# A change to a kernel

A Trainium2 kernel in raw Bass. Each change is traced through the code before it is run; then its result is given, and at the end why.

## The inputs

From the reference program:

~~~python
D_MODEL = 1024
BATCH = 1
SEQ = 256
DEPTH = 1
MIX_WIDTH = D_MODEL
PLE_DIM = 256
DA_WIDTH = MIX_WIDTH // 2
DA_HEADS = 4
DA_V_DIM = DA_WIDTH // DA_HEADS
DA_HEAD_DIM = DA_V_DIM // 2
ROT_DIM = DA_HEAD_DIM // 4
ROPE_THETA = 500000.0
Q_BLOCK = 128
HG_WIDTH = MIX_WIDTH - DA_WIDTH
HG_HEADS = 4
HG_KEY_DIM = HG_WIDTH // HG_HEADS
HG_VAL_DIM = HG_WIDTH // HG_HEADS
CHUNK = 64
D_FF = 2816
CONV_WIDTH = 3
EPS = 1e-6
IN_SPLIT_SIZES = (
    DA_HEADS * 2 * DA_HEAD_DIM,
    DA_HEADS * 2 * DA_HEAD_DIM,
    DA_HEADS * DA_V_DIM,
    HG_HEADS * HG_KEY_DIM,
    HG_HEADS * HG_KEY_DIM,
    HG_HEADS * HG_KEY_DIM,
    HG_HEADS * HG_VAL_DIM,
    HG_HEADS * HG_VAL_DIM,
)
IN_COLS = sum(IN_SPLIT_SIZES)
IN_SPLIT_POINTS = tuple(int(c) for c in np.cumsum(IN_SPLIT_SIZES)[:-1])
HEAD_DIM = 64
FOX_HEADS = 8
DSA_HEADS = 8
IDX_HEADS = 8
IDX_DIM = 32
TOPK_MAX = 256
ROPE_FRACTION = 4
N_SUBLAYERS = 3
NORM_EPS = 1e-6
FOX_WIDTH = FOX_HEADS * HEAD_DIM
def setup_inputs(seed=0):
    out = dict(first_inputs(seed))
    for name, value in second_inputs(seed + 1).items():
        if name != "x":
            out[name + "_2"] = value
    return out
def setup_inputs(seed=0):
    import zlib
    import numpy as np
    out = dict(_drawn_inputs(seed))
    spreads = {}
    factors = {'lam_q1': 8.0,
     'lam_k2': 2.871,
     'hg_lb_gamma': 3.599,
     'hg_norm_g': 2.838,
     'ffn_conv_b': 5.91,
     'norm_ple_g': 7.328,
     'ada_b_2': 3.561,
     'norm_g_2': 4.03,
     'fox_f_bias_2': 64.0,
     'fox_qk_g_2': 8.0,
     'dsa_qk_g_2': 8.0}
    for name, (base, spread) in spreads.items():
        noise = np.random.default_rng([zlib.crc32(name.encode()), seed]).standard_normal(out[name].shape)
        drawn = base * np.exp(spread * noise) if base else spread * noise
        out[name] = jnp.asarray(drawn.astype(out[name].dtype))
    for name, factor in factors.items():
        out[name] = (out[name] * factor).astype(out[name].dtype)
    return out
~~~

## The kernel

This version passes the check below. Parts that the changes do not touch are left out, as marked.

~~~python
from contextlib import ExitStack
import numpy as np
import concourse.bass as bass
from concourse import mybir
ALU = mybir.AluOpType
ACT = mybir.ActivationFunctionType
F32 = mybir.dt.float32
F32R = mybir.dt.float32r
I32 = mybir.dt.int32
BF16 = mybir.dt.bfloat16
AXX = mybir.AxisListType.X
P = 128
S = 256
TT = S // P
D = 1024
KT = D // P
FF = 2816
FSTEP = FF // 256
# ... lines 19 to 29 left out
IN1, OUT1, FFN1, PLE, PGATE = 0, 16, 20, 53, 54
FFN2, IN2, BRANCH, OUT2, FFN3, CHUNKS = 58, 91, 110, 114, 118, 151
RING = 3
IN1_COLS = [("zf", 2048), ("zf", 2304), ("zb", 2560), ("zb", 2816), ("hq", 1536), ("hq", 1792), ("g", 3584), ("g", 3840),
# ... lines 34 to 57 left out
        at += n
    return out, at
COL_A, NROW_A = offsets(ROWS_A)
COL_B, NROW_B = offsets(ROWS_B)
# ... lines 62 to 69 stand in the diff
    p = np.arange(P)
    def part(name):
        at = CONST_AT[name]
        return out[:, at:at + dict(CONST)[name]]
    part("ident")[p, p] = 1.0
    part("mean64")[:, :] = (p[:, None] // 64 == p[None, :] // 64) / 64.0
    part("causal")[:, P:] = np.where(p[None, :] <= p[:, None], 0.0, BIG)
# ... lines 77 to 92 left out
def two_blocks(nc, A, out):
    with ExitStack() as ctx:
# ... lines 95 to 99 left out
        def sem(name):
            if name not in sems:
                sems[name] = ctx.enter_context(nc.semaphore(name))
            return sems[name]
        raw = [sb(f"raw{r}", [2048]) for r in range(RING)]
        whi = [sb(f"whi{r}", [2048], F32R) for r in range(RING)]
        wlo = [sb(f"wlo{r}", [2048], F32R) for r in range(RING)]
        adacc = sb("adacc", [512])
        xT = sb("xT", [KT, S])
        hh = sb("hh", [KT, S], F32R)
        hl = sb("hl", [KT, S], F32R)
# ... lines 111 to 114 left out
        con = sb("con", [CONST_N])
# ... lines 116 to 120 left out
        small = sb("small", [64])
        gain0 = sb("gain0", [8])
# ... lines 123 to 128 left out
        SCR = 14400
# ... lines 130 to 133 left out
        def region(start=0):
            at = [start]
            def take(*shape):
                n = int(np.prod(shape))
                v = scr[:, at[0]:at[0] + n]
                at[0] += n
                assert at[0] <= SCR, at[0]
                if len(shape) == 2:
                    return v.rearrange("p (a b) -> p a b", b=shape[1])
                if len(shape) == 3:
                    return v.rearrange("p (a b c) -> p a b c", b=shape[1], c=shape[2])
                if len(shape) == 4:
                    return v.rearrange("p (a b c d) -> p a b c d", b=shape[1], c=shape[2], d=shape[3])
                return v
            return take
        psA = ps("psA", [4, 512])
        psX = ps("psX", [4, 512])
        psW = psX[:, 0:3, :]
# ... lines 152 to 155 left out
        accv = psA[:, :, :].rearrange("p a (b c) -> p (a b) c", b=2)
# ... lines 157 to 161 left out
        ident = cst("ident")
        mean64 = cst("mean64")
# ... lines 164 to 167 left out
        eps, zero, one, nlam = (small[:, i:i + 1] for i in range(4))
        eps2 = small[:, 5:6]
        halfpi = small[:, 4:5]
        tiny = small[:, 6:7]
        omlb, lb = small[:, 8:16], small[:, 16:24]
        subg = small[:, 24:25]
        foxg_q, dsag_q = small[:, 25:26], small[:, 26:27]
# ... lines 175 to 184 stand in the diff
        lamr = take(4, 64)
        lamp = take(2, 64)
        rowsG = take(P)
        take = region()
        ang, kr, red = take(3, S), take(3, S), take(3, S)
        take = region()
# ... lines 191 to 209 left out
        take = region()
# ... lines 211 to 220 left out
        take = region()
# ... lines 222 to 243 left out
        def chunk_src(w, c0, cols=256):
            return w.rearrange("(k p) n -> p k n", p=P)[:, :, c0:c0 + cols]
        def kview(buf, k):
            return buf[:, :].rearrange("p (k n) -> p k n", k=k)
        @block.sync
        def _(sp):
            def load(b, srcs, i=0):
                if b >= RING:
                    sp.wait_ge(sem("lo_ready"), b - 2 + 3 * i)
                for n, (dst, src) in enumerate(srcs):
                    sp.dma_start(dst, src).then_inc(sem(f"raw{b % 3}"), 16)
            def cols(b, w, c0):
                return [(kview(raw[b % 3], KT), chunk_src(w, c0))]
            def rows2(b, w, r0):
                rows = slice(r0, r0 + 256) if isinstance(r0, int) else bass.ds(r0, 256)
                return [(kview(raw[b % 3], 2), w[rows, :].rearrange("(k p) n -> p k n", p=P))]
            def coldyn(b, w, c0):
                if isinstance(c0, int):
# ... lines 262 to 269 stand in the diff
                "norm_mix": A["norm_mix_g"][0].rearrange("(k p) -> k p", p=P),
                "norm_ffn": A["norm_ffn_g"][0].rearrange("(k p) -> k p", p=P),
                "norm_ple": A["norm_ple_g"][0].rearrange("(k p) -> k p", p=P),
                "final": A["final_norm_g"].rearrange("(k p) -> k p", p=P),
                "subln": A["da_subln_g"], "hgnorm": A["hg_norm_g"],
                "ada_b": A["ada_b_2"][0].rearrange("(k p) -> k p", p=P),
# ... lines 276 to 279 left out
            sp.dma_start(rowsG[0:8, :], rows["norm_mix"]).then_inc(sem("gain_loaded"), 16)
            load(0, cols(0, A["w_in"][0], IN1_COLS[0][1]))
            load(1, cols(1, A["w_in"][0], IN1_COLS[1][1]))
            for table, at, dst in ((ROWS_A, COL_A, rowsA), (ROWS_B, COL_B, rowsB)):
                for name, cnt in table:
                    if name in rows:
                        sp.dma_start(dst[at[name]:at[name] + cnt, :], rows[name]).then_inc(small_load, 16)
            for name, key in (("foxg", "fox_qk_g_2"), ("dsag", "dsa_qk_g_2")):
# ... lines 288 to 303 stand in the diff
                    load(j, [(kview(raw[j % 3], 4), A["w_in"][0].rearrange("(k p) n -> p k n", p=P)[:, 4 * half:4 * half + 4, c0:c0 + 512])])
                else:
                    load(j, cols(j, A["w_in"][0], c0))
            for j in range(4):
                load(OUT1 + j, cols(OUT1 + j, A["w_out"][0], 256 * j))
            adaw = A["ada_w_2"][0].rearrange("(k p) n -> p k n", p=P)
            def ada(u, tile, r=0, cols=256, k0=0, ks=KT):
                if not (isinstance(u, int) and u == 0):
                    sp.wait_ge(sem(f"ada{r}_used"), u)
                c0 = P * tile
                c = slice(c0, c0 + cols) if isinstance(c0, int) else bass.ds(c0, cols)
                sp.dma_start(kview(adar[r], ks), adaw[:, k0:k0 + ks, c]).then_inc(sem(f"ada{r}_loaded"), 16)
# ... lines 316 to 321 left out
            def ffn(b, w1, w3, w2, piece, peel):
                load(b, cols(b, w1, 0))
                load(b + 1, cols(b + 1, w3, 0))
                if b == FFN1:
                    sp.wait_ge(sem("x_ready"), X_OUT1 + 1)
                    ada_unit(0)
                if peel > 1:
                    sp.wait_ge(sem("x_ready"), X_OUT2 + 1)
# ... lines 330 to 377 left out
            for g in range(4):
                t, half = g // 2, slice(512 * (g % 2), 512 * (g % 2) + 512)
                sp.wait_ge(sem("out_ready"), g + 1)
                sp.dma_start(o_v[:, t, half], xrow[:, t, half]).then_inc(sem("stored"), 16)
            sp.wait_ge(sem("stored"), 64)
# ... lines 383 to 387 left out
        def _(pool):
            pool.wait_ge(sem(f"raw{HI_POOL % 3}"), raw_count(HI_POOL))
            nc.gpsimd.tensor_copy(whi[HI_POOL % 3][:, :], raw[HI_POOL % 3][:, :]).then_inc(sem("hi_pool"), 1)
        @block.scalar
        def _(act):
            a_ = nc.scalar
            def hi(b, i=0):
                if isinstance(i, int) and b + 3 * i >= CHUNKS:
                    return
                assert b != HI_POOL
                act.wait_ge(sem(f"raw{b % 3}"), raw_count(b, i))
                if b >= RING:
                    act.wait_ge(sem("wt_used"), b - 2 + 3 * i)
                a_.copy(whi[b % 3][:, :], raw[b % 3][:, :]).then_inc(sem("hi_ready"), 1)
            def squares(m, ks, need):
                for k in ks:
                    act.wait_ge(sem("x_ready"), need(k))
                    a_.activation((nb2 if m == 3 else nb)[:, k, :], xT[:, k, :], ACT.Square).then_inc(sem("sq_ready"), 1)
            def need_pairs(at):
                return lambda k: at + (k // 2 + 1 if k < 7 else 5)
            def norm(m, need, shift, meanwhile=None, first=0):
                if m != 1 and m != 5:
                    a_.preload_act_table_set("natural_log_exp_and_others")
# ... lines 411 to 425 stand in the diff
                    act.wait_ge(sem("mean1_ready"), 1)
                    a_.activation(rootv[:, :], psS[:, 0:S], ACT.Ln, bias=eps).then_inc(sem("final_ln"), 1)
                    act.wait_ge(sem("final_ln"), 1)
                    a_.activation(rootv[:, :], rootv[:, :], ACT.Exp, scale=-0.5).then_inc(sem("final_ready"), 1)
            def level_exp(n):
# ... lines 431 to 437 stand in the diff
            act.wait_ge(sem("p_tr"), 1)
            a_.copy(pTh[:, :, :], psA[:, 3, :].rearrange("p (k s) -> p k s", k=2)).then_inc(sem("p_hi"), 1)
            def log_f(heads):
                act.wait_ge(sem("sg_ready"), heads[-1] // 4 * 2 + 2)
                act.wait_ge(sem("lb_ready"), 1)
                for d in heads:
                    a_.activation(lf[:, d, :], lf[:, d, :], ACT.Ln, bias=lb[:, d:d + 1],
                                  scale=omlb[:, d:d + 1]).then_inc(sem("lf_ready"), 1)
# ... lines 446 to 452 left out
            def log_keys(heads):
                act.wait_ge(sem("ksum_ready"), heads[-1] // 4 + 1)
                for d in heads:
                    a_.activation(kin[:, d, :], kin[:, d, :], ACT.Ln, bias=tiny, scale=omlb[:, d:d + 1]).then_inc(sem("lnk_ready"), 1)
            for j, (what, c0) in enumerate(IN1_COLS[:BESIDE1]):
# ... lines 458 to 466 left out
                if j != 12:
                    act.wait_ge(sem("wt_used"), IN1 + j + 1)
                if what in ("zf", "zb"):
                    d = (4 if what == "zb" else 0) + half
                    a_.activation(lf[:, d:d + 2, :], two, ACT.Sigmoid).then_inc(sem("sg_ready"), 1)
                    a_.activation(kin[:, d:d + 2, :], two, ACT.Sigmoid, scale=-1.0).then_inc(sem("in1_read_act"), 1)
                elif what == "g":
                    a_.copy(gT[:, half:half + 2, :], two).then_inc(sem("in1_read_act"), 1)
                elif what == "hq":
                    a_.copy(hqT[:, half:half + 2, :], two).then_inc(sem("in1_read_act"), 1)
                elif what == "dq":
                    act.wait_ge(sem("act_set"), 3)
                    a_.activation(qT[:, half:half + 2, :], two, ACT.Copy, scale=0.125).then_inc(sem("in1_read_act"), 1)
                elif what == "dk":
                    a_.copy(kT[:, half:half + 2, :], two).then_inc(sem("in1_read_act"), 1)
# ... lines 482 to 487 stand in the diff
                    log_f(range(4))
                    log_f(range(4, 8))
                    hi(IN1 + 7)
                    log_keys(range(4))
                    log_keys(range(4, 8))
                if j == 7:
# ... lines 494 to 504 left out
                    a_.activation(trig[:, :, 0, :], kr, ACT.Sin, bias=halfpi, scale=-1.0).then_inc(sem("act_set"), 1)
                    act.wait_ge(sem("lam_ready"), 2)
                    a_.preload_act_table_set("natural_log_exp_and_others")
                    a_.activation(lamt[:, 2:4], lamt[:, 0:2], ACT.Exp).then_inc(sem("lam_exp"), 1)
# ... lines 509 to 511 left out
            def norm_square(tag, half, count):
                act.wait_ge(sem(tag[1]), count)
                a_.activation(hn_sq[:, 2 * half:2 * half + 2, :], hg_src[half], ACT.Square).then_inc(sem(f"{tag[0]}_sq"), 1)
            def norm_root(tag, mean_bank):
                for half in range(2):
                    act.wait_ge(sem(f"{tag}_mean"), half + 1)
                    a_.activation(hn_rt[:, 2 * half:2 * half + 2, :], mean_bank(half).rearrange("p (a s) -> p a s", a=2),
                                  ACT.Ln, bias=eps).then_inc(sem(f"{tag}_ln"), 1)
                for half in range(2):
                    act.wait_ge(sem(f"{tag}_ln"), half + 1)
                    v = hn_rt[:, 2 * half:2 * half + 2, :]
                    a_.activation(v, v, ACT.Exp, scale=-0.5).then_inc(sem(f"{tag}_root"), 1)
            def norm_hi(tag, step):
                for half in range(2):
                    act.wait_ge(sem(f"{tag}_of"), half + 1)
                    at = step + 2 * half
                    a_.copy(oh[:, at:at + 2, :], hn_of[:, 2 * half:2 * half + 2, :]).then_inc(sem(f"{tag}_ohi"), 1)
            def da_exp(n):
# ... lines 530 to 532 left out
                for m in range(2):
                    a_.activation(da_p[n % 3][:, m, :], psX[:, 2 + n % 2, 256 * m:256 * m + 256], ACT.Exp,
                                  bias=da_s[:, 2 * n + m:2 * n + m + 1], scale=1.0,
                                  accum_out=da_s[:, 32 + 2 * n + m:33 + 2 * n + m]).then_inc(sem("da_exp"), 1)
# ... lines 537 to 546 left out
            act.wait_ge(sem("wt_used"), IN1 + 16)
            for t in range(2):
                a_.copy(dvt[:, t, :], psX[:, t, :]).then_inc(sem("in1_read_act"), 1)
# ... lines 550 to 573 left out
            def gate_rows():
                for half in range(2):
                    act.wait_ge(sem("gate_rows"), half + 1)
                    a_.copy(grow[:, 512 * half:512 * half + 512], psX[:, 2 + half, :]).then_inc(sem("gate_rows_set"), 1)
# ... lines 578 to 582 left out
                        act.wait_ge(sem("wt_used"), b + 3 * i + (1 if isinstance(i, int) and i == 0 else 0))
# ... lines 584 to 599 left out
                    act.wait_ge(sem("wt_used"), b + 5 + 3 * i)
# ... lines 601 to 621 left out
                    act.wait_ge(sem("x_ready"), X_PGATE + j - 1)
# ... lines 623 to 627 left out
                act.wait_ge(sem("wt_used"), PGATE + j + 1)
# ... lines 629 to 646 left out
                act.wait_ge(sem("wt_used"), IN2 + j + 1)
# ... lines 648 to 684 left out
            def head_exp(tag, h):
                for qt in range(2):
# ... lines 687 to 690 left out
                    a_.activation(v, v, ACT.Exp, bias=m_s[:, 32 + c:33 + c], scale=1.0,
                                  accum_out=m_s[:, 64 + c:65 + c]).then_inc(sem(f"{tag}_exp"), 1)
# ... lines 693 to 703 left out
            def relu_dots(i):
# ... lines 705 to 707 left out
                a_.activation(relu[i], psS[:, 0:512], ACT.Relu, scale=32 ** -0.5).then_inc(sem("ix_relu"), 1)
# ... lines 709 to 754 left out
            for c in range(2):
# ... lines 756 to 758 left out
                for t in range(2):
                    act.wait_ge(sem("mg_ready"), 2 * c + t + 1)
                    k = 4 * c + 2 * t
                    a_.copy(hh[:, k:k + 2, :], mg).then_inc(sem("mg_hi"), 1)
# ... lines 763 to 769 left out
            for t in range(TT):
                a_.copy(xrow[:, t, :], psA[:, 2 * t:2 * t + 2, :].rearrange("p a b -> p (a b)")).then_inc(sem("x_rows_set"), 1)
            ffn(FFN3, 2, gate_rows)
        @block.vector
        def _(dve):
# ... lines 775 to 780 left out
            def lo(b, i=0):
                if isinstance(i, int) and b + 3 * i >= CHUNKS:
                    return
                if b == HI_POOL:
                    dve.wait_ge(sem("hi_pool"), 1)
                else:
                    dve.wait_ge(sem("hi_ready"), b + 3 * i + (1 if b < HI_POOL else 0))
                v_.tensor_tensor(wlo[b % 3][:, :], raw[b % 3][:, :], whi[b % 3][:, :].bitcast(F32),
                                 ALU.subtract).then_inc(sem("lo_ready"), 1)
            def modulation(pieces, c0, c1):
                dve.wait_ge(sem("ada_fold"), pieces)
                link(v_.tensor_tensor(modT[:, c0:c1], psS[:, 256 + c0:256 + c1], colB("ada_b", c0, c1 - c0), ALU.add))
            def gains(s):
# ... lines 794 to 804 stand in the diff
                    v_.scalar_tensor_tensor(hh[:, 0, :], xT[:, 0, :], gain(0), rstd[:, :],
                                            ALU.mult, ALU.mult).then_inc(sem("hhi_ready"), 1)
                for k in range(KT):
                    v_.scalar_tensor_tensor(nb[:, k, :], xT[:, k, :], gain(k), rstd[:, :],
                                            ALU.mult, ALU.mult).then_inc(sem("hs_ready"), 1)
                if between:
                    between()
                for k in range(KT):
                    low(k)
# ... lines 814 to 816 left out
            v_.memset(zero, 0.0)
            v_.memset(zeros[:, :], 0.0)
            v_.memset(one, 1.0)
            v_.memset(eps2, EPS * EPS)
# ... lines 821 to 834 stand in the diff
            dve.wait_ge(sem("cols_ready"), 1)
            v_.tensor_scalar(subg, colA("subln"), 1.0 - LAMBDA_INIT, None, ALU.mult)
            gm = colB("gamma", 0, 16).rearrange("p (z l h) -> p z l h", z=2, l=2)
            ge = gex.rearrange("p (z l h) -> p z l h", z=2, l=2)
            mx = small[:, 8:16].rearrange("p (z h) -> p z h", z=2)
            link(v_.tensor_tensor(mx, gm[:, :, 0, :], gm[:, :, 1, :], ALU.max))
            v_.tensor_tensor(ge[:, :, 0, :], gm[:, :, 0, :], mx, ALU.subtract)
            v_.tensor_tensor(ge[:, :, 1, :], gm[:, :, 1, :], mx, ALU.subtract).then_inc(sem("gam_ready"), 1)
# ... lines 843 to 851 left out
            v_.tensor_tensor(pTl[:, :, :], psA[:, 3, :].rearrange("p (k s) -> p k s", k=2), pTh[:, :, :].bitcast(F32),
                             ALU.subtract).then_inc(sem("p_lo"), 1)
            def angles(part):
                magic = 12582912.0
                c1 = 6.28125
# ... lines 857 to 864 stand in the diff
                    v_.tensor_scalar(ang[:, 0:2, :], ang[:, 0:2, :], freq[:, 0:1], None, ALU.mult)
                    link(v_.tensor_scalar(ang[:, 2, :], ang[:, 2, :], freq[:, 1:2], None, ALU.mult))
                elif part == 1:
                    link(v_.tensor_scalar(kr, ang, float(1 / (2 * np.pi)), magic, ALU.mult, ALU.add))
                    link(v_.tensor_scalar(kr, kr, -magic, None, ALU.add))
                elif part == 2:
# ... lines 871 to 883 left out
            def diffs(n):
# ... lines 885 to 908 left out
                v_.tensor_tensor(k[:, :, :, H:B], bk[:, :, :, H:B], mb, ALU.subtract).then_inc(sem("lev_diff"), 1)
# ... lines 910 to 949 left out
            for j, (what, c0) in enumerate(IN1_COLS[:BESIDE1]):
                if j != 5:
                    lo(IN1 + j + 2)
                half = (j % 2) * 2
                if j < 3:
# ... lines 955 to 960 stand in the diff
                    v_.memset(E[:, :, :, 0:1], 0.0)
                    dve.wait_ge(sem("in1_read_act"), 2)
                    dve.wait_ge(sem("lb_ready"), 1)
# ... lines 964 to 973 left out
                if j == 4:
# ... lines 975 to 981 left out
                    v_.tensor_tensor(kf, Ef[:, :, :, 1:129], kf, ALU.subtract)
                    lo(IN1 + 7)
                    dve.wait_ge(sem("lnk_ready"), 8)
                    link(v_.tensor_tensor(kb, Eb[:, :, :, 0:128], kb, ALU.add))
# ... lines 986 to 991 stand in the diff
                if j in LEVEL_AT:
                    level(LEVEL_AT.index(j))
            def da_max(n):
# ... lines 995 to 1015 left out
            def norm_lo(tag, half, step):
                dve.wait_ge(sem(f"{tag}_ohi"), half + 1)
                at = step + 2 * half
                v_.tensor_tensor(ol[:, at:at + 2, :], hn_of[:, 2 * half:2 * half + 2, :], oh[:, at:at + 2, :].bitcast(F32),
                                 ALU.subtract).then_inc(sem(f"{tag}_olo"), 1)
# ... lines 1021 to 1050 left out
                norm_lo("da", half, 0)
            for j in range(4):
                if j:
                    lo(OUT1 + j + 2)
# ... lines 1055 to 1060 stand in the diff
            dve.wait_ge(sem("wt_used"), OUT1 + 4)
            v_.tensor_tensor(xT[:, 7, :], xT[:, 7, :], psW[:, 1, 0:S], ALU.add).then_inc(sem("x_ready"), 1)
            upp = psW[:, 1, :].rearrange("p (a s) -> p a s", a=2)
            def conv(f, nb_, i, first):
                dve.wait_ge(sem("wt_used"), nb_ + 1 + 3 * i)
                gatep = psW[:, 2 if first and isinstance(i, int) and i == 0 else 0, :].rearrange("p (a s) -> p a s", a=2)
# ... lines 1067 to 1078 left out
            def ada_piece(u, r=0, ks=KT, group=None):
                dve.wait_ge(sem(f"ada{r}_loaded"), 16 * (group if r else u) + 16)
# ... lines 1081 to 1101 left out
            def hidden(f, nb_, i, first):
                dve.wait_ge(sem("wt_used"), nb_ + 1 + 3 * i)
# ... lines 1104 to 1107 left out
            def hidden_lo(f, i, first, q=0):
                dve.wait_ge(sem("fhi_ready"), FSTEP * f + 1 + i + first)
                dve.wait_ge(sem("actf_ready"), FSTEP * f + 1 + i + first)
                v_.tensor_tensor(ol[:, q:q + 2, :], f_a, oh[:, q:q + 2, :].bitcast(F32), ALU.subtract).then_inc(sem("flo_ready"), 1)
# ... lines 1112 to 1118 left out
            def step(f, b, i):
                last = isinstance(i, int) and i == FSTEP - 2
# ... lines 1121 to 1187 left out
                        dve.wait_ge(sem("wt_used"), b + 33)
# ... lines 1189 to 1192 left out
                    ins.then_inc(sem("x_ready"), 1)
# ... lines 1194 to 1210 left out
            for j in range(4):
                lo(PGATE + j + 2)
                dve.wait_ge(sem("pg_sig"), j + 1)
                dve.wait_ge(sem("wt_used"), PLE + 1)
                if j == 3:
                    for t in range(2):
# ... lines 1217 to 1219 left out
                        v_.tensor_tensor(xT[:, 6 + t, :], xT[:, 6 + t, :], sg, ALU.add).then_inc(sem("x_ready"), 1)
# ... lines 1221 to 1224 left out
                v_.tensor_tensor(xT[:, v, :], xT[:, v, :], sg, ALU.add).then_inc(sem("x_ready"), 1)
            norm(3, lambda k: gain_f[:, k:k + 1], lambda k: modT[:, k:k + 1])
            dve.wait_ge(sem("final_ready"), 1)
            for k in range(KT):
                v_.scalar_tensor_tensor(xT[:, k, :], xT[:, k, :], colA("final", k), rootv[:, :],
                                        ALU.mult, ALU.mult).then_inc(sem("x_ready"), 1)
# ... lines 1231 to 1285 left out
                        v_.tensor_scalar(fk2[r, h, :], Fone[r], cst("sel")[r, t:t + 1], None, ALU.mult)
# ... lines 1287 to 1289 left out
            for j in range(FOX):
                if j == 3:
                    dve.wait_ge(sem("in2_read_act"), 1)
                    v_.tensor_scalar(lgs[0][0:8, :], mcT[0:8, :], ffb, None, ALU.add).then_inc(sem("ff_x"), 1)
                if j == 6:
                    normed(4)
# ... lines 1296 to 1302 stand in the diff
                        ins = v_.memset(Fone[64 * half:64 * half + 8, :], 1.0)
                    link(ins)
                if j == 2:
                    link(v_.memset(ikb, 0.0))
# ... lines 1307 to 1339 left out
            def out_lo(tag, base, c):
                dve.wait_ge(sem(f"{tag}_ohi"), c + 1)
                dst = slice(4 * base + 2 * c, 4 * base + 2 * c + 2)
                v_.tensor_tensor(ol[:, dst, :], psA[:, 2 + c, :].rearrange("p (a s) -> p a s", a=2),
                                 oh[:, dst, :].bitcast(F32), ALU.subtract).then_inc(sem(f"{tag}_olo"), 1)
            causal = cst("causal")
# ... lines 1346 to 1355 left out
            def admitted(qt):
                d = (sc0, sc1[:, P:2 * P])[qt]
                v_.tensor_tensor(d, d, cst("admit")[:, P:2 * P], ALU.add).then_inc(sem("ix_sum"), 1)
# ... lines 1359 to 1431 left out
            for c in range(2):
                lo(BRANCH + 2 * c + 2)
                lo(BRANCH + 2 * c + 3)
                dve.wait_ge(sem("wt_used"), BRANCH + 2 * c + 2)
                for t in range(2):
# ... lines 1437 to 1449 left out
                    v_.tensor_tensor(hl[:, k:k + 2, :], mg, hh[:, k:k + 2, :].bitcast(F32),
                                     ALU.subtract).then_inc(sem("mg_lo"), 1)
            for j in range(4):
                lo(OUT2 + j + 2)
                if j < 3:
                    dve.wait_ge(sem("wt_used"), OUT2 + j + 1)
                else:
                    dve.wait_ge(sem("out2_half"), 1)
                for t in range(2):
                    k = 2 * j + t
                    if k == 7:
                        dve.wait_ge(sem("wt_used"), OUT2 + 4)
                    y = psX[:, t, 0:S] if j == 3 else psA[:, j, 256 * t:256 * t + 256]
                    v_.scalar_tensor_tensor(xT[:, k, :], y, modT[:, 40 + k:41 + k],
                                            xT[:, k, :], ALU.mult, ALU.add).then_inc(sem("x_ready"), 1)
# ... lines 1465 to 1467 left out
        def _(pe):
            def have(b, i=0):
                pe.wait_ge(sem("lo_ready"), b + 1 + 3 * i)
# ... lines 1471 to 1480 left out
            def gemm(b, bank, xh, xl, i=0):
# ... lines 1482 to 1486 left out
                ins.then_inc(sem("wt_used"), 1)
            def gemm_pair(b, banks, m, warm=0, between=None):
                for _w in range(warm):
                    pe.matmul(psW[:, 2, :], zeros[:, :], zeros[:, 0:1].broadcast_to([P, 512]), start=True, stop=True, skip_group_check=True)
                for n in range(2):
                    have(b + n)
# ... lines 1493 to 1499 stand in the diff
                            pe.matmul(dst, wl[:, k, P * t:P * t + P], hh[:, k, :], start=False, stop=False, skip_group_check=True)
                if between:
                    between()
                for n in range(2):
# ... lines 1504 to 1510 stand in the diff
                    ins.then_inc(sem("wt_used"), 1)
            def gemm_halves(b, halves, xh, xl, first_half, free, between):
                have(b)
                for t in range(2):
# ... lines 1515 to 1519 left out
                    ins.then_inc(sem("wt_used" if t else first_half), 1)
# ... lines 1521 to 1534 left out
            def tok_half(b, dst, t):
                if t == 0:
                    have(b)
                for k in range(KT):
                    ins = mm3t(dst, (b, KT), lambda w: w[:, k, :], hh[:, k, P * t:P * t + P], hl[:, k, P * t:P * t + P], k == 0, k == KT - 1)
                return ins
            def gemm_tok(b, bank):
                for t in range(2):
# ... lines 1543 to 1549 stand in the diff
                    ins.then_inc(sem("mean_ready"), 1)
            def means(m, ks=range(KT)):
# ... lines 1552 to 1567 stand in the diff
                pe.transpose(psS[:, P:P + NROW_B], rowsB[0:NROW_B, :], ident[0:NROW_B, 0:NROW_B]).then_inc(sem("cols_tr"), 1)
                pe.wait_ge(sem("p_loaded"), 16)
                for k in range(2):
                    for t in range(TT):
                        ins = pe.transpose(psA[:, 3, 256 * k + P * t:256 * k + P * t + P], ptok[:, t, P * k:P * k + P], ident)
                ins.then_inc(sem("p_tr"), 1)
# ... lines 1574 to 1589 left out
            def scores(n, m):
# ... lines 1591 to 1595 left out
                    pe.wait_ge(sem("da_sc0"), n + 1)
                r = slice(64 * m, 64 * m + 64)
                pe.matmul(psX[:, 2 + n % 2, 256 * m:256 * m + 256], qT[r, h, P * qt:P * qt + P], kT[r, h, :],
# ... lines 1599 to 1607 stand in the diff
                    free(j - 3)
                if j >= 12:
                    for t in range(2):
                        ins = gemm_tok512(IN1 + j, psW[:, t, :], j % 2, t)
                    ins.then_inc(sem("wt_used"), 1)
# ... lines 1613 to 1652 left out
            gemm_tok512(IN1 + 14, psX[:, 1, :], 0, 1).then_inc(sem("wt_used"), 1)
# ... lines 1654 to 1658 left out
            gemm_tok512(IN1 + 15, psX[:, 1, :], 1, 1).then_inc(sem("wt_used"), 1)
# ... lines 1660 to 1695 left out
            for j in range(3):
                for t in range(2):
                    ins = out_piece(j, t, range(4), False, True)
                ins.then_inc(sem("wt_used"), 1)
            gemm_halves(OUT1 + 3, psW[:, 0:2, 0:S], oh, ol, "out1_half", lambda t: pe.wait_ge(sem("x_ready"), X_OUT1 + 1 + t),
# ... lines 1701 to 1705 left out
            def down(b, i, f, first):
                have(b, i)
                pe.wait_ge(sem("flo_ready"), FSTEP * f + i + first)
                if f == 2:
# ... lines 1710 to 1712 left out
                    ins.then_inc(sem("wt_used"), 1)
# ... lines 1714 to 1717 left out
                ins.then_inc(sem("wt_used"), 1)
# ... lines 1719 to 1725 left out
            def ffn(b, f, m, acc_free):
# ... lines 1727 to 1762 left out
                for o in range(KT):
                    if o >= 4:
                        pe.wait_ge(sem("x_ready"), X_DOWN[f] + o - 3)
# ... lines 1766 to 1768 left out
                    ins.then_inc(sem("acc_done" if o < KT - 1 else "wt_used"), 1)
# ... lines 1770 to 1777 left out
            pe.wait_ge(sem("x_ready"), X_FFN1 + KT)
            have(PLE)
            for o in range(KT):
                for k in range(2):
                    ins = mm3(accv[:, o, :], (PLE, 2), lambda w: w[:, k, P * o:P * o + P], pTh[:, k, :], pTl[:, k, :],
                              o % 2 == 0 and k == 0, k == 1)
            ins.then_inc(sem("wt_used"), 1)
            gemm_pair(PGATE, [psW[:, 0, :], psW[:, 1, :]], 2)
# ... lines 1786 to 1792 stand in the diff
                pe.wait_ge(sem("pg_sig"), 3)
                pe.wait_ge(sem("gsq_ready"), KT)
                gain_means(range(4))
            gemm_halves(PGATE + 3, psW[:, 0:2, 0:S], hh, hl, "pg_half", lambda t: pe.wait_ge(sem("pg_sig"), 1 + t), first_gain_means)
            gain_means(range(4, KT - 1))
            for k in range(KT):
                if k == 3:
                    gain_means([KT - 1]).then_inc(sem("mean_ready"), 1)
# ... lines 1801 to 1803 left out
            def head_mean(n):
# ... lines 1805 to 1810 left out
                pe.matmul(psS[:, 0:w], mean64, m_sq[:, 0:w], start=True, stop=True).then_inc(sem("m_mean"), 1)
# ... lines 1812 to 1818 left out
            for j in range(2, FOX):
# ... lines 1820 to 1824 left out
                elif (what, c0) == ("misc", 1):
                    gemm_half(IN2 + j, psW[:, j % 3, 0:S], 0).then_inc(sem("wt_used"), 1)
# ... lines 1827 to 1840 left out
            def head_pt(tag, h):
# ... lines 1842 to 1849 left out
                pe.matmul(bank[:, 256:384], p[:, 256:384], d[:, 1, :], start=False, stop=True, skip_group_check=True).then_inc(sem(f"{tag}_pt"), 1)
            def head_pv(tag, v_of, h):
# ... lines 1852 to 1857 left out
                pe.matmul(dst[:, P:2 * P], v_of(h, 1), w[:, 256:384], start=False, stop=True,
                          skip_group_check=True).then_inc(sem(f"{tag}_pv"), 1)
# ... lines 1860 to 1882 left out
                    ins.then_inc(sem("wt_used"), 1)
# ... lines 1884 to 1952 left out
                    ins.then_inc(sem("wt_used"), 1)
# ... lines 1954 to 1972 left out
                    ins.then_inc(sem("wt_used"), 1)
# ... lines 1974 to 1979 left out
            pe.wait_ge(sem("x_ready"), X_OUT2 + KT)
# ... lines 1981 to 1991 left out
def kernel(**inputs):
# ... lines 1993 to 1996 left out
    for name in _NAMES:
        a = np.ascontiguousarray(inputs[name])
        arrays[f"in_{name}"] = a
        args[name] = nc.dram_tensor(f"in_{name}", a.shape, mybir.dt.from_np(a.dtype), kind="ExternalInput").ap()
    arrays["in_consts"] = constants()
    args["consts"] = nc.dram_tensor("in_consts", (P, CONST_N), F32, kind="ExternalInput").ap()
# ... lines 2003 to 2006 left out
~~~

## The check

Each version is built for the chip and then run in the instruction-level simulator with its race detector on. The run must end, and the outputs must be finite and agree with the reference within bounds. A version can fail by a data race, a semaphore race, a deadlock, NaN or inf, wrong values, a read of memory that it has not written, or a refusal by the build. The simulator fills memory that was never written with NaN and refuses most reads of bytes that still belong to an earlier tile.

## Change 1, to the kernel above

~~~diff
--- before.py
+++ after.py
@@ -62,8 +62,8 @@
 SWAP_A = [8, 9, 10, 11, 12, 13, 14, 15, 0, 1, 2, 3, 4, 5, 6, 7] + list(range(16, 32))
 SWAP_I = [4, 5, 6, 7, 0, 1, 2, 3] + list(range(8, 32))
 LEVELS = [128, 64, 32, 16, 8, 4, 2]
-CONST = [("ident", 128), ("mean64", 128), ("causal", 256),
-         ("admit", 256), ("levels", 128 * (len(LEVELS) - 1)), ("freq", 2), ("sel", 4), ("fold", 32)]
+CONST = [("ident", 128), ("freq", 2), ("mean64", 128), ("causal", 256),
+         ("admit", 256), ("levels", 128 * (len(LEVELS) - 1)), ("sel", 4), ("fold", 32)]
 CONST_AT, CONST_N = offsets(CONST)
 def constants():
     out = np.zeros((P, CONST_N), np.float32)
@@ -175,10 +175,12 @@
         lamt = small[:, 28:32]
         condT = small[:, 32:40]
         ffb = small[0:8, 40:41]
+        row_sq, row_ln, row_rs = small[:, 41:43], small[:, 43:45], small[:, 45:47]
         gex = small[:, 48:64]
         gain_f, gain_s = small[:, 48:56], small[:, 56:64]
-        take = region()
-        xtok = take(TT, D)
+        take = region(SCR - 48 - 2 * TT * D)
+        xtok, xn = take(TT, D), take(TT, D)
+        take = region(TT * D)
         ptok = take(TT, S)
         rowsA, rowsB = take(P), take(P)
         posi = take(3, S)
@@ -262,8 +264,9 @@
                     return cols(b, w, c0)
                 return [(kview(raw[b % 3], KT), w.rearrange("(k p) n -> p k n", p=P)[:, :, bass.ds(c0, 256)])]
             small_load = sem("small_loaded")
-            sp.dma_start(con[:, 0:P], A["consts"][:, 0:P]).then_inc(sem("id_loaded"), 16)
-            sp.dma_start(xtok, A["x"][0].rearrange("(t p) d -> p t d", p=P)).then_inc(sem("x_loaded"), 16)
+            for t in range(TT):
+                sp.dma_start(xtok[:, t, :], A["x"][0, P * t:P * t + P, :]).then_inc(sem(f"x{t}_loaded"), 16)
+            sp.dma_start(con[:, 0:P + 2], A["consts"][:, 0:P + 2]).then_inc(sem("id_loaded"), 16)
             rows = {
                 "conv_w": A["ffn_conv_w"][0].rearrange("j (k p) -> (j k) p", p=P),
                 "conv_b": A["ffn_conv_b"][0].rearrange("(k p) -> k p", p=P),
@@ -288,16 +291,17 @@
                 a = COL_B[name]
                 for half in range(2):
                     sp.dma_start(rowsB[a:a + 2, 64 * half:64 * half + 64], A[key][0]).then_inc(small_load, 16)
+            load(2, cols(2, A["w_in"][0], IN1_COLS[2][1]))
             sp.dma_start(ptok, A["p"][0, 0].rearrange("(t p) d -> p t d", p=P)).then_inc(sem("p_loaded"), 16)
-            load(2, cols(2, A["w_in"][0], IN1_COLS[2][1]))
             sp.dma_start(posi[:, 0, :].bitcast(I32), A["positions"][0].partition_broadcast(P)).then_inc(sem("pos_loaded"), 16)
             for j in (1, 2):
                 sp.dma_start(posi[:, j, :].bitcast(I32), A["positions_2"][0].partition_broadcast(P)).then_inc(sem("pos_loaded"), 16)
+            load(3, cols(3, A["w_in"][0], IN1_COLS[3][1]))
             for j, name in enumerate(("lam_q1", "lam_k1", "lam_q2", "lam_k2")):
-                sp.dma_start(lamr[:, j, :], A[name][0].partition_broadcast(P)).then_inc(sem("pos_loaded"), 16)
-            sp.dma_start(ffb, A["fox_f_bias_2"].rearrange("a h -> h a")).then_inc(sem("pos_loaded"), 16)
-            sp.dma_start(con[:, P:CONST_N], A["consts"][:, P:CONST_N]).then_inc(sem("con_loaded"), 16)
-            for j in range(3, 16):
+                sp.dma_start(lamr[:, j, :], A[name][0].partition_broadcast(P)).then_inc(sem("lam_loaded"), 16)
+            sp.dma_start(ffb, A["fox_f_bias_2"].rearrange("a h -> h a")).then_inc(sem("lam_loaded"), 16)
+            sp.dma_start(con[:, P + 2:CONST_N], A["consts"][:, P + 2:CONST_N]).then_inc(sem("con_loaded"), 16)
+            for j in range(4, 16):
                 what, c0 = IN1_COLS[j]
                 if what in ("hv", "dv"):
                     half, c0 = j % 2, c0 - 256 * (j % 2)
@@ -411,15 +415,15 @@
                 squares(m, range(first, KT), need)
                 if meanwhile:
                     meanwhile()
-                act.wait_ge(sem("mean_ready"), m + 1)
+                act.wait_ge(sem("mean_ready"), m)
                 if m == 3:
                     a_.activation(rootv[:, :], psW[:, 2, 0:S], ACT.Ln, bias=eps2).then_inc(sem("ln_done"), 1)
                 else:
                     a_.activation(rootv[:, :], psS[:, 0:S], ACT.Ln, bias=eps).then_inc(sem("ln_done"), 1)
-                act.wait_ge(sem("ln_done"), m + 1)
+                act.wait_ge(sem("ln_done"), m)
                 a_.activation(rstd[:, :], rootv[:, :], ACT.Exp, scale=-0.5).then_inc(sem("root_ready"), 1)
                 for k in range(1 if m in (1, 2) else 0, KT):
-                    act.wait_ge(sem("hs_ready"), KT * m + k + 1)
+                    act.wait_ge(sem("hs_ready"), KT * (m - 1) + k + 1)
                     a_.activation(hh[:, k, :], nb[:, k, :], ACT.Identity,
                                   bias=shift(k)).then_inc(sem("hhi_ready"), 1)
                 if m == 3:
@@ -431,7 +435,19 @@
                 act.wait_ge(sem("lev_diff"), n + 1)
                 a_.activation(qk[n % 2], qk[n % 2], ACT.Exp).then_inc(sem("lev_exp"), 1)
             act.wait_ge(sem("small_set"), 1)
-            norm(0, lambda k: k // 2 + 1, lambda k: zero, lambda: hi(0))
+            a_.preload_act_table_set("natural_log_exp_and_others")
+            for t in range(TT):
+                act.wait_ge(sem(f"x{t}_loaded"), 16)
+                a_.activation(xn[:, t, :], xtok[:, t, :], ACT.Square, accum_out=row_sq[:, t:t + 1]).then_inc(sem("row_sq"), 1)
+                act.wait_ge(sem("row_sq"), t + 1)
+                a_.activation(row_ln[:, t:t + 1], row_sq[:, t:t + 1], ACT.Ln, bias=eps, scale=1.0 / D).then_inc(sem("row_ln"), 1)
+                act.wait_ge(sem("row_ln"), t + 1)
+                a_.activation(row_rs[:, t:t + 1], row_ln[:, t:t + 1], ACT.Exp, scale=-0.5).then_inc(sem("row_rs"), 1)
+            hi(0)
+            act.wait_ge(sem("gain_set"), 1)
+            for k in range(4, KT):
+                act.wait_ge(sem("xn_tr"), k // 2 + 1)
+                a_.activation(hh[:, k, :], accv[:, k, :], ACT.Identity, bias=zero, scale=gain0[:, k:k + 1]).then_inc(sem("h0_act"), 1)
             hi(2)
             act.wait_ge(sem("gam_ready"), 1)
             a_.activation(gex, gex, ACT.Exp).then_inc(sem("gam_exp"), 1)
@@ -482,6 +498,10 @@
                 elif j == 13:
                     for t in range(2):
                         a_.copy(hvt[:, t, :], psW[:, t, :]).then_inc(sem("in1_read_act"), 1)
+                if j == 2:
+                    for q in range(4):
+                        act.wait_ge(sem("x_tr"), q + 1)
+                        a_.copy(xT[:, 2 * q:2 * q + 2, :], accv[:, 2 * q:2 * q + 2, :]).then_inc(sem("x_ready"), 1)
                 if j == 3:
                     hi(IN1 + 6)
                     a_.preload_act_table_set("natural_log")
@@ -794,11 +814,11 @@
                 link(v_.scalar_tensor_tensor(gain2[:, 8 * s:8 * s + 8], modT[:, 24 * s + 8:24 * s + 16], 1.0,
                                              colB("norm_g", 8 * s, 8), ALU.add, ALU.mult))
             def norm(m, gain, shift, between=None):
-                dve.wait_ge(sem("root_ready"), m + 1)
+                dve.wait_ge(sem("root_ready"), m)
                 def low(k):
-                    dve.wait_ge(sem("hhi_ready"), KT * m + k + 1)
+                    dve.wait_ge(sem("hhi_ready"), KT * (m - 1) + k + 1)
                     if m in (1, 2) and k == 0:
-                        dve.wait_ge(sem("hs_ready"), KT * m + 1)
+                        dve.wait_ge(sem("hs_ready"), KT * (m - 1) + 1)
                     v_.scalar_tensor_tensor(hl[:, k, :], nb[:, k, :], shift(k), hh[:, k, :].bitcast(F32),
                                             ALU.add, ALU.subtract).then_inc(sem("hlo_ready"), 1)
                 if m in (1, 2):
@@ -821,14 +841,21 @@
             v_.memset(halfpi, float(np.pi / 2))
             v_.memset(tiny, 1e-37)
             v_.memset(eps, EPS).then_inc(sem("small_set"), 1)
-            for j in range(4):
-                dve.wait_ge(sem("x_tr"), j + 1)
-                v_.tensor_copy(xT[:, 2 * j:2 * j + 2, :], accv[:, 2 * j:2 * j + 2, :]).then_inc(sem("x_ready"), 1)
             dve.wait_ge(sem("gain_tr"), 1)
             v_.tensor_copy(gain0[:, :], psW[:, 0, 0:8]).then_inc(sem("gain_set"), 1)
+            for t in range(TT):
+                dve.wait_ge(sem("row_rs"), t + 1)
+                v_.tensor_scalar(xn[:, t, :], xtok[:, t, :], row_rs[:, t:t + 1], None, ALU.mult).then_inc(sem("xn_ready"), 1)
+            dve.wait_ge(sem("gain_set"), 1)
+            for k in range(4):
+                dve.wait_ge(sem("xn_tr"), k // 2 + 1)
+                v_.tensor_scalar(hh[:, k, :], accv[:, k, :], gain0[:, k:k + 1], None, ALU.mult).then_inc(sem("h0_dve"), 1)
             lo(0)
-            dve.wait_ge(sem("gain_set"), 1)
-            norm(0, lambda k: gain0[:, k:k + 1], lambda k: zero, lambda: lo(1))
+            for k in range(KT):
+                dve.wait_ge(*((sem("h0_dve"), k + 1) if k < 4 else (sem("h0_act"), k - 3)))
+                v_.scalar_tensor_tensor(hl[:, k, :], accv[:, k, :], gain0[:, k:k + 1], hh[:, k, :].bitcast(F32),
+                                        ALU.mult, ALU.subtract).then_inc(sem("h0_lo"), 1)
+            lo(1)
             dve.wait_ge(sem("cols_tr"), 1)
             v_.tensor_copy(colsA[:, :], psS[:, 0:NROW_A])
             v_.tensor_copy(colsB[:, :], psS[:, P:P + NROW_B]).then_inc(sem("cols_ready"), 1)
@@ -857,8 +884,8 @@
                 c2 = float(np.float32(int((2 * np.pi - c1) * 2 ** 18) / 2 ** 18))
                 c3 = float(np.float32(2 * np.pi - c1 - c2))
                 if part == 0:
-                    dve.wait_ge(sem("pos_loaded"), 128)
-                    dve.wait_ge(sem("con_loaded"), 16)
+                    dve.wait_ge(sem("pos_loaded"), 48)
+                    dve.wait_ge(sem("id_loaded"), 16)
                     freq = cst("freq")
                     v_.tensor_scalar(negid[:, :], ident, -1.0, None, ALU.mult)
                     link(v_.tensor_copy(ang, posi.bitcast(I32)))
@@ -955,6 +982,7 @@
                     angles(j)
                 if j == 2:
                     angles(3)
+                    dve.wait_ge(sem("lam_loaded"), 80)
                     for i in range(2):
                         v_.tensor_tensor_reduce(lamp[:, i, :], lamr[:, 2 * i, :], lamr[:, 2 * i + 1, :], 1.0, 0.0,
                                                 ALU.mult, ALU.add, lamt[:, i:i + 1]).then_inc(sem("lam_ready"), 1)
@@ -986,6 +1014,7 @@
                     diffs(0)
                 if j == 9:
                     dve.wait_ge(sem("act_set"), 3)
+                    dve.wait_ge(sem("con_loaded"), 16)
                     dve.wait_ge(sem("lam_exp"), 1)
                     v_.scalar_tensor_tensor(nlam, lamt[:, 3:4], -LAMBDA_INIT, lamt[:, 2:3], ALU.add,
                                             ALU.subtract).then_inc(sem("setup_done"), 1)
@@ -1055,6 +1084,7 @@
                 if j < 3:
                     dve.wait_ge(sem("wt_used"), OUT1 + j + 1)
                     x = xT[:, 2 * j:2 * j + 2, :]
+                    dve.wait_ge(sem("x_ready"), 4)
                     v_.tensor_tensor(x, x, psW[:, j % 3, :].rearrange("p (a s) -> p a s", a=2), ALU.add).then_inc(sem("x_ready"), 1)
             dve.wait_ge(sem("out1_half"), 1)
             v_.tensor_tensor(xT[:, 6, :], xT[:, 6, :], psW[:, 0, 0:S], ALU.add).then_inc(sem("x_ready"), 1)
@@ -1296,7 +1326,7 @@
                 lo(IN2 + j + 2)
                 if j == 0:
                     v_.memset(Fc, 0.0)
-                    dve.wait_ge(sem("hlo_ready"), 5 * KT)
+                    dve.wait_ge(sem("hlo_ready"), 4 * KT)
                     link(v_.memset(Fone, 0.0))
                     for half in range(2):
                         v_.memset(Fc[64 * half + 32:64 * half + 40, :], -1.0)
@@ -1493,7 +1523,7 @@
                     wh, wl = (kview(x, KT) for x in (whi[(b + n) % 3], wlo[(b + n) % 3]))
                     for k in range(KT):
                         if n == 0:
-                            pe.wait_ge(sem("hhi_ready"), KT * m + k + 1)
+                            pe.wait_ge(sem("hhi_ready"), KT * (m - 1) + k + 1)
                         for t in range(2):
                             dst = banks[n][:, 256 * t:256 * t + 256]
                             pe.matmul(dst, wh[:, k, P * t:P * t + P], hh[:, k, :], start=(k == 0 and t == 0), stop=False, skip_group_check=True)
@@ -1504,7 +1534,7 @@
                     wh = kview(whi[(b + n) % 3], KT)
                     for k in range(KT):
                         if n == 0:
-                            pe.wait_ge(sem("hlo_ready"), KT * m + k + 1)
+                            pe.wait_ge(sem("hlo_ready"), KT * (m - 1) + k + 1)
                         for t in range(2):
                             ins = pe.matmul(banks[n][:, 256 * t:256 * t + 256], wh[:, k, P * t:P * t + P], hl[:, k, :],
                                             start=False, stop=(k == KT - 1), skip_group_check=True)
@@ -1543,7 +1573,7 @@
                     ins = tok_half(b, bank[:, 256 * t:256 * t + 256], t)
                 ins.then_inc(sem("wt_used"), 1)
             def mean(m, k):
-                pe.wait_ge(sem("sq_ready"), KT * m + k + 1)
+                pe.wait_ge(sem("sq_ready"), KT * (m - 1) + k + 1)
                 ins = pe.matmul(psS[:, 0:S], ones1k[:, :], nb[:, k, :], start=(k == 0), stop=(k == KT - 1),
                                 skip_group_check=True)
                 if k == KT - 1:
@@ -1552,16 +1582,21 @@
                 for k in ks:
                     mean(m, k)
             pe.wait_ge(sem("id_loaded"), 16)
-            pe.wait_ge(sem("x_loaded"), 16)
-            for k in range(KT):
-                for t in range(TT):
-                    ins = pe.transpose(accv[:, k, P * t:P * t + P], xtok[:, t, P * k:P * k + P], ident)
-                if k % 2:
-                    ins.then_inc(sem("x_tr"), 1)
             pe.wait_ge(sem("gain_loaded"), 16)
             pe.transpose(psW[:, 0, 0:8], rowsG[0:8, :], ident[0:8, 0:8]).then_inc(sem("gain_tr"), 1)
-            pe.wait_ge(sem("small_set"), 1)
-            means(0)
+            for t in range(TT):
+                pe.wait_ge(sem("xn_ready"), t + 1)
+                for k in range(KT):
+                    ins = pe.transpose(accv[:, k, P * t:P * t + P], xn[:, t, P * k:P * k + P], ident)
+                    if t and k % 2:
+                        ins.then_inc(sem("xn_tr"), 1)
+            def x_columns():
+                pe.wait_ge(sem("p_lo"), 1)
+                for k in range(KT):
+                    for t in range(TT):
+                        ins = pe.transpose(accv[:, k, P * t:P * t + P], xtok[:, t, P * k:P * k + P], ident)
+                    if k % 2:
+                        ins.then_inc(sem("x_tr"), 1)
             def rows_and_p():
                 pe.wait_ge(sem("small_loaded"), 16 * 16)
                 pe.transpose(psS[:, 0:NROW_A], rowsA[0:NROW_A, :], ident[0:NROW_A, 0:NROW_A])
@@ -1599,9 +1634,30 @@
                           start=(m == 0), stop=True, skip_group_check=True).then_inc(sem("da_sc" if m else "da_sc0"), 1)
             def free(j):
                 pe.wait_ge(sem(IN1_READ[j][0]), IN1_READ[j][1])
+            def first_pair(n, part, x, ready):
+                w = kview((wlo if part else whi)[n], KT)
+                for k in range(KT):
+                    if ready:
+                        pe.wait_ge(*ready(k))
+                    for t in range(2):
+                        ins = pe.matmul(psW[:, n, 256 * t:256 * t + 256], w[:, k, P * t:P * t + P], x[:, k, :],
+                                        start=(part == 0 and x is hh and k == 0 and t == 0), stop=False, skip_group_check=True)
+                return ins
             pe.wait_ge(sem("gain_set"), 1)
-            gemm_pair(IN1, [psW[:, 0, :], psW[:, 1, :]], 0, 0, rows_and_p)
+            pe.wait_ge(sem("hi_ready"), 1)
+            first_pair(0, 0, hh, lambda k: (sem("h0_dve"), k + 1) if k < 4 else (sem("h0_act"), k - 3))
+            pe.wait_ge(sem("lo_ready"), 1)
+            first_pair(0, 1, hh, None)
+            pe.wait_ge(sem("hi_pool"), 1)
+            first_pair(1, 0, hh, None)
+            first_pair(0, 0, hl, lambda k: (sem("h0_lo"), k + 1)).then_inc(sem("wt_used"), 1)
+            first_pair(1, 0, hl, None)
+            rows_and_p()
+            pe.wait_ge(sem("lo_ready"), 2)
+            first_pair(1, 1, hh, None).then_inc(sem("wt_used"), 1)
             for j in range(2, BESIDE1):
+                if j == 3:
+                    x_columns()
                 if j == 12:
                     free(10)
                 if j >= 3 and j != 13:
@@ -1786,7 +1842,7 @@
             gemm(PGATE + 2, psW[:, 2, :], hh, hl)
             def gain_means(ks):
                 for k in ks:
-                    pe.wait_ge(sem("sq_ready"), KT * 3 + k + 1)
+                    pe.wait_ge(sem("sq_ready"), KT * 2 + k + 1)
                     ins = pe.matmul(psW[:, 2, 0:S], gsq[:, k, :], nb2[:, k, :], start=(k == 0), stop=(k == KT - 1), skip_group_check=True)
                 return ins
             def first_gain_means():
~~~

### Trace

1. The hunks in order.
- `CONST`: `freq` moves to columns 128:130, behind `ident`.
- Layout: `row_sq`, `row_ln`, `row_rs` in `small[:, 41:47]`; `xtok`, `xn` at the top of `scr`; `ptok` onward restarts at 2048.
- SP: x loads per tile on `x0_loaded`, `x1_loaded`; `id_loaded` covers 130 columns.
- SP: `load(2)` and `load(3)` move up; lam and `ffb` loads go to `lam_loaded`.
- ACT `norm`: counts drop by one norm.
- ACT: `norm(0)` becomes row statistics, `hi(0)`, and `hh[4:8]` read from `accv`.
- ACT at j == 2: `accv` to `xT` copies, incrementing `x_ready`.
- DVE `norm`: counts drop by one norm.
- DVE: writes `xn`, `hh[0:4]`, `hl` from `accv`.
- DVE `angles`: waits `pos_loaded` 48 and `id_loaded`.
- DVE: new waits `lam_loaded` 80, `con_loaded`, `x_ready` 4; `hlo_ready` becomes 4·KT.
- PE: counts drop; transposes of `xn`; `x_columns`; `first_pair` replaces `gemm_pair(IN1)`; `gain_means` count.

2. Layout in floats. `SCR - 48 - 2*TT*D` = 14400 − 48 − 4096 = 10256. `xtok` is 10256:12304 and `xn` is 12304:14352, inside `SCR`. `ptok` starts at 2048, where it stood behind the old `xtok`. Then `rowsA` 2560, `rowsB` 2688, `posi` 2816:3584, `lamr` 3584:3840, `lamp` 3840:3968, `rowsG` 3968:4096. `ang`, `kr`, `red` cover 0:2304. `small[:, 41:47]` sits between `ffb` at 40 and `gex` at 48, so it is free. `xtok` now lives until `x_columns` at PE's j == 3; the regions that could overlap 10256:12304 are left out.

3. Renumbered counts. With norm 0 gone, norm m is the m-th incrementer. For m = 1: `mean_ready` 1, `ln_done` 1, `root_ready` 1, and `hs_ready`, `hhi_ready`, `hlo_ready`, `sq_ready` run 1..8. For m = 3, `sq_ready` runs 17..24, matching `KT * 2 + k + 1`. `hlo_ready` at `4 * KT` marks the end of norm 4, as `5 * KT` did. `gsq_ready` and `mean1_ready` belong to later norms. `x_ready` still gets four increments first, now from ACT, and the new `dve.wait_ge(sem("x_ready"), 4)` puts DVE's first add after all four. The counts agree.

4. DMA counts. `pos_loaded` has three DMAs, 48 in full. `lam_loaded` has five, 80 in full. `load(3)` waits `lo_ready >= 1`, given by `lo(0)`, which needs `hi(0)` and the `xn_tr` waits before it. Those depend on the x, id, gain and chunk 0 loads, all issued earlier on SP, so no cycle forms. `ffb` is read by DVE long after the `lam_loaded` wait.

5. Row statistics. ACT writes `xn[:, t]` with `Square` and the accumulator into `row_sq`, then waits `row_sq`, then `row_ln`. DVE waits `row_rs >= t + 1` before overwriting `xn[:, t]` and reading `xtok[:, t]`; the chain carries `x{t}_loaded`. PE waits `xn_ready >= t + 1`. Each hop has its semaphore.

6. Banks of `accv`. `psA` is [4, 512] fp32, one bank per index. The rearrange `"p a (b c) -> p (a b) c", b=2` puts `accv[:, k]` in bank k // 2. PE increments `xn_tr` at t = 1 for k = 1, 3, 5, 7. The Trainium skill (PSUM — Partial Sum Buffer) states that matmuls start and complete in program order, so count q means bank q − 1 is finished. DVE's `hh` loop for k = 0..3 waits 1, 1, 2, 2 and reads banks 0, 0, 1, 1. ACT's loop for k = 4..7 waits 3, 3, 4, 4 and reads banks 2, 2, 3, 3. These loops avoid each other and PE's remaining writes.

7. The `hl` loop on DVE reads `accv[:, k, :]` again.
- k = 0..3: waits `h0_dve >= k + 1`, banks 0 and 1, which ACT does not touch.
- k = 4: waits `h0_act >= 1` and reads bank 2.
- k = 5: waits `h0_act >= 2`, bank 2, both ACT reads there done.
- k = 6: waits `h0_act >= 3` and reads bank 3.
- k = 7: waits `h0_act >= 4`.

Is ACT out of bank 2 at k = 4? `h0_act` reaches 1 when ACT's k = 4 activation completes. ACT's next instruction reads `accv[:, 5, :]`, also bank 2, all 128 partitions. Its only wait is `xn_tr >= 3`, already met. Nothing makes it wait for `h0_lo`, and nothing makes DVE's k = 4 wait for `h0_act >= 2`.

Do DVE's earlier waits order it? `lo(0)` waits `hi_ready >= 1`, from `hi(0)`, which precedes ACT's `hh` loop. The `h0_dve` waits concern DVE alone. So DVE's read of `accv[:, 4]` and ACT's read of `accv[:, 5]` have no ordering edge. The same holds at k = 6 against ACT's k = 7 in bank 3.

The Trainium skill (PSUM — Partial Sum Buffer) states that a ScalarE read and a VectorE read of one bank and quadrant collide even on disjoint columns, and that guarding must go by bank. In time, DVE has `lo(0)` and four `hl` operations before k = 4, so it may arrive after ACT has left; the missing edge stands on every schedule. This is an unordered PSUM bank conflict.

8. `first_pair`. The gain transpose in `psW[:, 0]` is read out before `pe.wait_ge(sem("gain_set"), 1)`. `start` is set only for part 0, `hh`, k = 0, t = 0, once per bank; the t = 1 half finds cleared bits and overwrites, later matmuls add. The products are whi·hh, wlo·hh, whi·hl for both chunks, as before. `hi_pool` guards `whi[1]` if `HI_POOL` is 1; its value is left out. No matmul carries `stop=True`, and all pass `skip_group_check=True`; the printed lines show no refusal.

9. `rows_and_p` writes `psA[:, 3]`, which holds `accv[6:8]`. Before it, `first_pair(0, 0, hl, ...)` waited `h0_lo >= 8`, which follows `h0_act >= 4`. Bank 3 is free of readers by then.

10. `x_columns` overwrites all four banks after `p_lo >= 1`. That increment follows DVE's read of `psA[:, 3]`; the wait before it sits in lines left out. Banks 0 to 2 were released by `h0_lo`. ACT's copy q waits `x_tr >= q + 1` and reads bank q while PE writes bank q + 1. ACT reaches it at j == 2 after `wt_used >= 3`, which PE gives before j == 3, so no cycle. Later PE writes into `psA` against these copies lie in lines left out.

11. `con_loaded`. `angles(0)` used to carry this wait for DVE; it now needs only `ident` and `freq`. The wait returns at j == 9, before `setup_done`. Reads of `levels` before that point cannot be seen.

12. Weighing. The counts, the accumulation and the layout close on printed lines. The one fault that follows from printed lines is step 7: DVE and ACT read banks 2 and 3 of `psA` with no semaphore between them, early in the run and ahead of the unseen risks of steps 2, 10 and 11. Whether the detector flags the missing edge or only a true overlap in time is not known. The forecast is a data race by PSUM bank conflict.

Verdict before the run: it fails with a data race (chance of passing: 35 in 100).

### Result

The version failed with a data race.

~~~text
PsumBankConflict: PSUM bank conflict (core 0): DVE READ(psA) and the earlier Activation READ(psA) both use PSUM bank 2, partitions 0-31, and nothing orders them: the earlier instruction is Activation instruction #9 and engine DVE is only synchronized with Activation instructions through #8.
Prior Instruction I-434 : ACT Activation wait:S[xn_tr]>=3 out=[dt.float32r@hh_set+1280:[[2048, 128], [1, 256]]] in=[dt.float32@psA_set+1280:[[2048, 128], [1, 256]], dt.float32@small_set+1:[[64, 128], [1, 1]], dt.float32@gain0_set+5:[[8, 128], [1, 1]], 0] func=ActivationFunctionType.Identity  update:S[h0_act]++1
Current Instruction I-1469 : DVE TensorScalarPtr wait:S[h0_act]>=1 out=[dt.float32r@hl_set+1024:[[2048, 128], [1, 256]]] in=[dt.float32@psA_set+1024:[[2048, 128], [1, 256]], dt.float32@gain0_set+4:[[8, 128], [1, 1]], dt.float32@hh_set+1024:[[2048, 128], [1, 256]]] op0=AluOpType.mult reverse0=False op1=AluOpType.subtract reverse1=False apply_transpose=False is_tensor_scalar_addr=False is_scalar_tensor_tensor=True is_tensor_tensor_scan=False negate_second_output=False  update:S[h0_lo]++1
~~~

## Trying a fix

Step 7 found it: I-1469 is DVE's `hl` operation at k = 4, waiting `h0_act` >= 1, and I-434 is ACT's read at k = 5, both in bank 2. The same slip stands at k = 6 against k = 7 in bank 3. DVE has to wait for both ACT reads of a bank: counts 2 and 4.

~~~diff
--- before.py
+++ after.py
@@ -853,5 +853,5 @@
             lo(0)
             for k in range(KT):
-                dve.wait_ge(*((sem("h0_dve"), k + 1) if k < 4 else (sem("h0_act"), k - 3)))
+                dve.wait_ge(*((sem("h0_dve"), k + 1) if k < 4 else (sem("h0_act"), 2 * (k // 2) - 2)))
                 v_.scalar_tensor_tensor(hl[:, k, :], accv[:, k, :], gain0[:, k:k + 1], hh[:, k, :].bitcast(F32),
                                         ALU.mult, ALU.subtract).then_inc(sem("h0_lo"), 1)
~~~

The waits become `h0_act` >= 2, 2, 4, 4 for k = 4 to 7, so ACT has left bank 2 or 3 before DVE reads it. ACT's four increments depend only on `xn_tr`, `gain_set` and work before them, never on `h0_lo`, so no cycle forms. What remains is hidden: overlaps with `xtok` near 10256, readers of the constants before the moved `con_loaded` wait, and later users of `psA`. Chance of passing: 70 in 100.

The patched version passed the check.

The passing run confirms that waits of 2, 2, 4, 4 order both pairs, in bank 2 and in bank 3; the patched version was not run on a chip. The patch cures the fault and adds no more order than the banks need. It gives up only the overlap of DVE's reads at k = 4 and k = 6 with ACT's next read in the same bank. The rest of the change stays.

## Why change 1 failed

The deciding rule comes from the Trainium skill (PSUM — Partial Sum Buffer): a ScalarE read and a VectorE read in one bank and quadrant collide, even on disjoint columns. Before the change only DVE read `accv` here, copying it to `xT`; norm 0 then worked from `xT` and `nb` in SBUF.

On a chip, an overlap in time raises `PSUM_COLLISION` and colliding readers mostly get wrong data, by the same page; whether these two overlap there is not run.

The trace in hindsight. The forecast before the first run was right, by the real cause, and step 7 decided it. The result settles step 12's doubt: the detector reports the missing edge ("nothing orders them"). The patched version settles step 8's doubt about `stop`: `first_pair` still sets no `stop=True`, and the whole check passes, readers of these sums included. Step 8 also left the value of `HI_POOL` open, and steps 2, 10 and 11 rested on left-out lines; the patched version shows no fault there in the simulator.

To carry over. When a change splits the reads of one PSUM tensor between ScalarE and VectorE, map every slice to its bank and run the wait counts per trip. A wait for the one slice consumed is too small where the other engine's next read lies in the same bank and quadrant and nothing else orders the two reads.
